# A change to a kernel

A Trainium2 kernel in Tile. Each change is traced through the code before it is run; then its result is given, and at the end why.

## The inputs

From the reference program:

~~~python
D_MODEL = 1024
BATCH = 1
SEQ = 256
DEPTH = 2
MEM_LEN = 256
NORM_EPS = 1e-6
D_FF = 2816
A_HEADS = 8
A_HEAD_DIM = 64
A_WIDTH = A_HEADS * A_HEAD_DIM
A_RANK_W = 64
A_RANK_A = 64
A_RANK_G = 128
A_LN_EPS = 64e-5
B_HEADS = 8
B_QK_DIM = 64
B_V_DIM = 128
B_QK_WIDTH = B_HEADS * B_QK_DIM
B_V_WIDTH = B_HEADS * B_V_DIM
B_CHUNK = 128
B_GN_EPS = 1e-5
ROPE_BASE = 10000.0
X_HEADS = 4
X_HEAD_DIM = D_MODEL // X_HEADS
A_SHIFT_SIZES = (A_WIDTH, A_WIDTH, A_WIDTH, A_RANK_W, A_RANK_A, A_RANK_G)
A_SHIFT_WIDTH = sum(A_SHIFT_SIZES)
B_SIZES = (B_QK_WIDTH, B_QK_WIDTH, B_V_WIDTH, B_V_WIDTH)
B_IN_WIDTH = sum(B_SIZES)
IN_WIDTH = A_SHIFT_WIDTH + B_IN_WIDTH + 2 * D_MODEL
kernel_name = "hybrid_rwkv7_retention_macaron"
~~~

The reference program's inputs, by name, type and shape:

~~~text
x: float32 [1, 256, 1024]
mem: float32 [1, 256, 1024]
positions: int32 [1, 256]
norm_g: float32 [2, 4, 1024]
ffn_w_in: float32 [2, 2, 1024, 5632]
ffn_w_out: float32 [2, 2, 2816, 1024]
mix_w_in: float32 [2, 1024, 6912]
mix_gate_b: float32 [2, 2, 1024]
shift_mu: float32 [2, 1792]
a_w0: float32 [2, 512]
a_w_up: float32 [2, 64, 512]
a_a0: float32 [2, 512]
a_a_up: float32 [2, 64, 512]
a_g_up: float32 [2, 128, 512]
a_k_k: float32 [2, 512]
a_k_a: float32 [2, 512]
a_r_k: float32 [2, 8, 64]
a_ln: float32 [2, 2, 512]
b_gn: float32 [2, 1024]
w_branch_a: float32 [2, 512, 1024]
w_branch_b: float32 [2, 1024, 1024]
mix_w_out: float32 [2, 1024, 1024]
mem_norm: float32 [2, 1024]
cross_w_q: float32 [2, 1024, 1024]
cross_w_kv: float32 [2, 1024, 2048]
cross_w_o: float32 [2, 1024, 1024]
final_norm: float32 [1024]
~~~

## The kernel

This version passes the check below. Parts that the changes do not touch are left out, as marked.

~~~python
import math
from collections import deque
from contextlib import ExitStack
import numpy as np
import concourse.bass as bass
import concourse.tile as tile
from concourse import bacc, mybir
F32 = mybir.dt.float32
F32R = mybir.dt.float32r
I32 = mybir.dt.int32
AF = mybir.ActivationFunctionType
ALU = mybir.AluOpType
AX = mybir.AxisListType
P = 128
D = 1024
DFF = 2816
DEPTH = 2
CDEC = math.exp(-0.5)
MAGIC = 12582912.0
def make_consts():
    f = np.float32
    i = np.arange(P)
# ... lines 23 to 49 left out
    for _ in range(4):
# ... lines 51 to 53 left out
        e -= 12
    c["freq"] = np.broadcast_to(np.concatenate([fr, fr]).astype(f), (P, 64)).copy()
    c["_pieces"] = pieces
    x0 = np.zeros((P, 16, 32), f)
# ... lines 58 to 63 left out
    def __init__(s):
        s.t = math.inf
class Em:
    def __init__(s):
        s.now = 0.0
        s.tasks = []
        s.n = 0
        s.idle = 0.0
    def spawn(s, gen, prio):
        s.n += 1
        s.tasks.append([s.now, prio, s.n, gen])
    def rt(s, t):
        return t[0].t if isinstance(t[0], Event) else t[0]
    def run(s):
        while s.tasks:
            best = None
            nxt = math.inf
            for t in s.tasks:
                r = s.rt(t)
                if r <= s.now:
                    if best is None or (t[1], t[2]) < (best[1], best[2]):
                        best = t
                else:
                    nxt = min(nxt, r)
            if best is None:
                assert nxt < math.inf, ("stuck", [(t[1], t[3].__name__) for t in s.tasks])
                s.idle += nxt - s.now
                s.now = nxt
                continue
            try:
                y = next(best[3])
            except StopIteration:
                s.tasks.remove(best)
                continue
            best[0] = y if isinstance(y, Event) else s.now + y
class Slots:
    def __init__(s, pool, n, prefix, shape):
        s.pool, s.prefix, s.shape = pool, prefix, shape
        s.free_ = deque(range(n))
        s.used = {}
        s.low = n
        s.names = {}
    def alloc(s, name, dtype=F32, shape=None):
        assert s.free_, (s.prefix, "exhausted", sorted(x[1] for x in s.used.values()))
        i = s.free_.popleft()
        s.low = min(s.low, len(s.free_))
        t = s.pool.tile(list(shape or s.shape), dtype, name=name, tag=f"{s.prefix}{i}")
        s.used[id(t)] = (i, name, t)
        return t
    def free(s, *ts):
        for t in ts:
            i, _, _ = s.used.pop(id(t))
            s.free_.append(i)
class Weights:
    def __init__(s, k, bufs):
        s.k, s.bufs = k, bufs
        s.seq, s.tiles = [], {}
        s.loaded = s.taken = s.done_ = 0
    def fill(s, n=99):
        while s.loaded < min(len(s.seq), s.done_ + min(n, s.bufs)):
            s.tiles[s.loaded] = s.k.load_w(*s.seq[s.loaded][1:])
            s.loaded += 1
    def next(s, key):
        assert s.seq[s.taken][0] == key, (s.seq[s.taken][0], key)
        s.fill()
        t = s.tiles.pop(s.taken)
        s.taken += 1
        return t
    def done(s, n=1):
        s.done_ += n
        s.fill()
class K:
    NW = 7
    NRAW = 5
    NA = 49
    T_XG, T_W = 57000.0, 6000.0
    def __init__(s, ctx, tc, A):
        s.tc, s.nc, s.A = tc, tc.nc, A
        nc = s.nc
        ep = ctx.enter_context
        s.em = Em()
        s.const = ep(tc.tile_pool(name="const", bufs=1))
        s.rawp = ep(tc.tile_pool(name="raw", bufs=s.NRAW))
        s.wp = ep(tc.tile_pool(name="wp", bufs=s.NW))
        s.sm = ep(tc.tile_pool(name="sm", bufs=2))
        s.up = ep(tc.tile_pool(name="up", bufs=1))
        s.dram = ep(tc.tile_pool(name="dram", bufs=1, space=bass.MemoryType.DRAM))
        s.ar = Slots(ep(tc.tile_pool(name="ar", bufs=1)), s.NA, "a", (P, 512))
        s.ps = Slots(ep(tc.tile_pool(name="ps", bufs=1, space=bass.MemoryType.PSUM)), 8, "p", (P, 512))
        s.W = Weights(s, s.NW)
        s.setup()
        c = s.const
        s.hT = c.tile([P, 8, 256], F32, name="hT")
        s.gcol = c.tile([P, 112], F32, name="gcol")
        nc.scalar.dma_start(s.gcol, A["gcol"])
        nc.sync.dma_start(s.hT[:, 0:2, :], A["xT"][:, 0:2, :])
        s.ident = c.tile([P, P], F32, name="ident")
        nc.gpsimd.dma_start(s.ident, A["ident"])
        s.cols = c.tile([P, 8], F32, name="cols")
        nc.gpsimd.dma_start(s.cols, A["cols"])
        s.nhalf = c.tile([P, 8], F32, name="nhalf")
        nc.gpsimd.memset(s.nhalf, -0.5)
        s.ones = c.tile([P, P], F32, name="ones")
        nc.gpsimd.memset(s.ones, 1.0)
        s.onesr = c.tile([P, P], F32R, name="onesr")
        nc.gpsimd.tensor_copy(s.onesr, s.ones)
        s.cumr = c.tile([P, P], F32R, name="cumr")
        s.masks = c.tile([P, 2, P], I32, name="masks")
        s.gam = c.tile([P, 2, 2, 8], F32, name="gam")
        s.rot = [c.tile([P, 64], F32, name=f"rot{t}") for t in range(2)]
        s.S0 = c.tile([P, 4, P], F32, name="S0")
    def mm(s, out, l, r, start, stop):
        s.nc.tensor.matmul(out, l, r, start=start, stop=stop)
        n = 1
        for d in r.shape[1:]:
            n *= d
        s.em.now += n * 0.4225 if r.dtype == F32R else max(212.0, n * 1.68)
    def mm3(s, out, ah, al, bh, bl, start, stop):
        s.mm(out, ah, bh, start, False)
        s.mm(out, ah, bl, False, False)
        s.mm(out, al, bh, False, stop)
    def tr(s, out, src):
        s.nc.tensor.transpose(out, src, s.ident)
        s.em.now += 110.0
    def hp(s, gen):
        while True:
            with s.tc.high_priority():
                try:
                    y = next(gen)
                except StopIteration:
                    return
            yield y
    def psneed(s, n):
        while len(s.ps.free_) < n:
            yield 250.0
    def arneed(s, n):
        while len(s.ar.free_) < n:
            yield 250.0
    def split(s, hi, lo, src):
        s.nc.scalar.activation(hi, src, AF.Copy)
        s.nc.vector.tensor_tensor(lo, src, hi.bitcast(F32), ALU.subtract)
    def row(s, ap, name):
        t = s.ar.alloc(name)
        s.nc.gpsimd.dma_start(t, ap.partition_broadcast(P))
        return t
    def load_w(s, view, n, c):
        nc = s.nc
        raw = s.rawp.tile([P, n, c], F32, name="raw", tag="raw")
        wh = s.wp.tile([P, n, c], F32R, name="wh", tag="wh")
        wl = s.wp.tile([P, n, c], F32R, name="wl", tag="wl")
        if s.W.loaded == 0:
            for k in range(n):
                nc.sync.dma_start(raw[:, k:k + 1], view[:, k:k + 1])
            for k in range(n):
                s.split(wh[:, k], wl[:, k], raw[:, k])
            return wh, wl
        nc.sync.dma_start(raw, view)
        s.split(wh, wl, raw)
        return wh, wl
    def pow_(s, out, src, n):
        s.nc.gpsimd.tensor_tensor(out, src, s.nhalf[:, :n], ALU.pow)
    def stats(s, src, n, eps):
        nc = s.nc
        sq = s.ar.alloc("sq0"), s.ar.alloc("sq1")
        ss = s.sm.tile([P, 2], F32, name="ss", tag="ss")
        for i in range(2):
            nc.scalar.activation(sq[i], src[i], AF.Square, accum_out=ss[:, i:i + 1])
        s.ar.free(*sq)
        x = s.sm.tile([P, 1], F32, name="sx", tag="sx")
        nc.vector.tensor_tensor(x, ss[:, 0:1], ss[:, 1:2], ALU.add)
        nc.vector.tensor_scalar(x, x, 1.0 / n, eps, ALU.mult, ALU.add)
        r = s.sm.tile([P, 1], F32, name="rstd", tag="rstd")
        s.pow_(r, x, 1)
        return r
    def wcols(s, key, dram, c0, c):
        v = dram[:, c0:c0 + c].rearrange("(k p) f -> p k f", p=P)
        n = v.shape[1]
        step = 2 if c > 256 else 4
        for k in range(0, n, step):
            s.W.seq.append((key, v[:, k:k + step, :], min(step, n - k), c))
    def wrows(s, key, dram, r0, r):
        v = dram[r0:r0 + r, :].rearrange("(k p) f -> p k f", p=P)
        for k in range(r // P):
            s.W.seq.append((key, v[:, k:k + 1, :], 1, D))
    def unit(s, X, key, K, c, ps):
        k = 0
        while k < K:
            wh, wl = s.W.next(key)
            for j in range(wh.shape[1]):
                if X == s.Xu:
                    yield s.ev_u[k // 2]
                for t in range(2):
                    s.mm3(ps[t][:, :c], *X(t, k), wh[:, j, :], wl[:, j, :], k == 0, k == K - 1)
                yield 0
                k += 1
            s.W.done()
    def unit_k(s, X, key, K, nc_, ps):
        k = 0
        while k < K:
            wh, wl = s.W.next(key)
            for j in range(wh.shape[1]):
                if X == s.Xt:
                    yield s.ev_u[k // 2]
                xh, xl = X(k)
                for c in range(nc_):
                    o = ps[c // 2][:, c % 2 * 256:c % 2 * 256 + 256]
                    cs = slice(c * P, (c + 1) * P)
# ... lines 271 to 275 left out
    def acc_t(s, X, key, k0, nk, acc, start):
        for k in range(nk):
            wh, wl = s.W.next(key)
            xh, xl = X(k0 + k)
            for c in range(8):
                cs = slice(c * P, (c + 1) * P)
                s.mm3(acc[c // 2][:, c % 2 * 256:c % 2 * 256 + 256], wh[:, 0, cs], wl[:, 0, cs], xh, xl,
                      start and k == 0 and c % 2 == 0, False)
                if c % 2:
                    yield 0
            s.W.done()
# ... lines 287 to 300 left out
    def acc_chunk(s, X, key, k0, nk, acc, start):
        for k in range(nk):
            wh, wl = s.W.next(key)
            xh, xl = X(k0 + k)
            for t in range(2):
                tok = slice(t * P, (t + 1) * P)
                for n in range(2):
                    cs = slice(n * 512, n * 512 + 512)
                    s.mm3(acc[t][n], xh[:, tok], xl[:, tok], wh[:, 0, cs], wl[:, 0, cs], start and k == 0, False)
                yield 0
            s.W.done()
# ... lines 312 to 325 left out
    def new_u(s, l, i):
        uh = s.uh = s.up.tile([P, 8, 256], F32R, name="uh", tag="uh")
        ul = s.ul = s.up.tile([P, 8, 256], F32R, name="ul", tag="ul")
        s.gi = (l * 4 + i) * 8
        s.ev_u = [Event() for _ in range(4)]
        s.ev_st = Event()
        s.Xu = lambda t, k: (uh[:, k, t * P:(t + 1) * P], ul[:, k, t * P:(t + 1) * P])
        s.Xt = lambda k: (uh[:, k, :], ul[:, k, :])
    def prep(s, j):
        with s.tc.high_priority():
            s.prep_u(2 * j)
            s.prep_u(2 * j + 1)
        if s.tail[1] in (0, 3):
            s.prep_ss(j, 12549.0, 5000.0, s.nc.vector)
        else:
            s.prep_ss(j, 6435.0, 3483.0, s.nc.vector)
    def prep_u(s, k):
        nc = s.nc
        g = s.gcol[:, s.gi + k:s.gi + k + 1]
        nc.scalar.activation(s.uh[:, k, :], s.hT[:, k, :], AF.Copy, scale=g)
        nc.vector.scalar_tensor_tensor(s.ul[:, k, :], s.hT[:, k, :], g, s.uh[:, k, :].bitcast(F32), ALU.mult, ALU.subtract)
    def prep_ss(s, j, early, wait, eng):
# ... lines 348 to 350 left out
        with s.tc.high_priority():
# ... lines 352 to 356 left out
            if j == 3:
                eng.tensor_tensor(s.ss[:, 0, :], s.ss[:, 0, :], s.ss[:, 1, :], ALU.add)
                s.em.spawn(s.norm(s.ss, s.ev_st, early, wait), 1)
        s.ev_u[j].t = s.em.now + 3990.0
    def norm(s, ss, ev, early, wait):
        nc = s.nc
# ... lines 363 to 368 left out
        x = s.sm.tile([P, 2], F32, name="rx", tag="rx")
        dh = s.ar.alloc("diagh", F32R, (P, 256))
        dl = s.ar.alloc("diagl", F32R, (P, 256))
        rb = s.sm.tile([P, 256], F32, name="rb", tag="rb")
        hf = s.sm.tile([P, 2], F32, name="rhf", tag="rhf")
        r = s.sm.tile([P, 2], F32, name="rst", tag="rst")
# ... lines 375 to 393 left out
        s.ps.free(b)
        s.rb = rb.unsqueeze(1).broadcast_to([P, 2, 256])
        ev.t = s.em.now + 947.0
    def start(s):
        nc = s.nc
# ... lines 399 to 413 left out
        for j in range(4):
            s.prep_ss(j, 11414.0, 6590.0, nc.gpsimd)
            s.ev_u[j].t = 0.0
    def hl(s, src, name):
        hi = s.ar.alloc(name + "h", F32R, (P, 2, 256))
        lo = s.ar.alloc(name + "l", F32R, (P, 2, 256))
        s.split(hi, lo, src.rearrange("p (c t) -> p c t", c=2))
        return hi, lo
    def pair(s, name):
        return [(s.ar.alloc(name + "h", F32R, (P, 2, 256)), s.ar.alloc(name + "l", F32R, (P, 2, 256))) for _ in range(2)]
    def pairs(s, pr):
        return lambda k: tuple(x[:, k % 2, :] for x in pr[k // 2])
    def transp(s, src, t, pr):
        b = s.ps.alloc("tp")
        for i in range(4):
            s.tr(b[:, i * P:(i + 1) * P], src[:, i * P:(i + 1) * P])
        bv = b.rearrange("p (a t) -> p a t", a=4)
        for j in range(2):
            hi, lo = (x[:, :, t * P:(t + 1) * P] for x in pr[j])
            s.split(hi, lo, bv[:, 2 * j:2 * j + 2, :])
        s.ps.free(b)
    def ffn_w(s, l, f):
        win, wout = s.A["ffn_w_in"][l, f], s.A["ffn_w_out"][l, f]
        prev = None
        for c0 in range(0, DFF, 512):
            c = min(512, DFF - c0)
            s.wcols("g", win, c0, c)
            s.wcols("u", win, DFF + c0, c)
            if prev is not None:
                s.wrows("o", wout, prev, 512)
            prev = c0
        s.wrows("o", wout, prev, DFF - prev)
    def ffn(s):
# ... lines 447 to 451 left out
        if end:
            s.em.spawn(s.h_tok(), 5)
        for c0 in range(0, DFF, 512):
            c = min(512, DFF - c0)
# ... lines 456 to 491 left out
            if pend:
# ... lines 493 to 497 left out
                X = s.pairs(pend)
# ... lines 499 to 508 left out
        X = s.pairs(pend)
# ... lines 510 to 545 left out
    def setup(s):
        for l in range(DEPTH):
            s.ffn_w(l, 0)
            s.mix_w(l)
            s.cross_w(l)
            s.ffn_w(l, 1)
    def main(s):
        s.phases = [(l, i) for l in range(DEPTH) for i in range(4)]
        s.new_u(0, 0)
        s.start()
        for n, (l, i) in enumerate(s.phases):
            s.tail = s.phases[n + 1] if n + 1 < len(s.phases) else None
            if i == 1:
                yield from s.mix(l)
            elif i == 2:
                yield from s.cross(l)
            else:
                yield from s.ffn()
    def next_norm(s):
        s.new_u(*s.tail)
# ... lines 566 to 581 left out
    def mix_w(s, l):
        A = s.A
# ... lines 584 to 587 left out
        s.wcols("av", win, 1024, 512)
        s.wcols("bq", win, 1792, 512)
        s.wcols("bk", win, 2304, 512)
        for n in range(2):
            s.wcols("bv", win, 2816 + 512 * n, 512)
        for n in range(2):
            s.wcols("bg", win, 3840 + 512 * n, 512)
        for n in range(2):
            s.wcols("gA", win, 4864 + 512 * n, 512)
        for n in range(2):
            s.wcols("gB", win, 5888 + 512 * n, 512)
        for n in range(2):
            s.wcols("brB", A["w_branch_b"][l], 512 * n, 512)
        for n in range(2):
            s.wcols("xk", A["cross_w_kv"][l], 512 * n, 512)
        s.wcols("xv", A["cross_w_kv"][l], D, 512)
        for n in range(2):
            s.wcols("brA", A["w_branch_a"][l], 512 * n, 512)
        s.wrows("mo", A["mix_w_out"][l], 0, D)
    def evac(s, ps, name, free=True):
        out = []
        for t in range(2):
            z = s.ar.alloc(name)
            s.nc.scalar.activation(z, ps[t], AF.Copy, scale=s.rst[t])
            s.ps.free(ps[t])
            out.append(z)
        return out
    def col(s, i, p0=0, p1=P):
        return s.cols[p0:p1, i:i + 1]
    def mix(s, l):
        nc, A = s.nc, s.A
        em = s.em
        X = s.Xu
        def two():
            yield from s.psneed(2)
            return [s.ps.alloc("z"), s.ps.alloc("z")]
        smu = A["shift_mu"][l]
        rows = {n: s.row(a, n) for n, a in (("muk", smu[512:1024]), ("kkr", A["a_k_k"][l]), ("kar", A["a_k_a"][l]),
                                            ("mur", smu[0:512]), ("muv", smu[1024:1536]))}
        ps = yield from two()
        yield from s.unit(X, "lo", 8, 256, ps)
        if l == 0:
            cum = s.ar.alloc("cum")
            nc.gpsimd.dma_start(cum[:, 0:P], A["cum"])
            nc.gpsimd.tensor_copy(s.cumr, cum[:, 0:P])
            s.ar.free(cum)
            nc.gpsimd.dma_start(s.masks, A["masks"])
            nc.gpsimd.dma_start(s.gam, A["gam"])
            nc.gpsimd.memset(s.S0, 0.0)
        R = s.R = {"rows": rows}
        for n in ("w", "a", "k", "r", "v", "bq", "bk", "bv", "ya", "yb", "S0", "sol", "gv", "bon"):
            R["ev_" + n] = Event()
        em.spawn(s.hp(s.rw_low(l, ps)), 3)
        ps = yield from two()
        yield from s.unit(X, "ak", 8, 512, ps)
        yield s.ev_st
        em.spawn(s.hp(s.rw_k(l, s.evac(ps, "zk"))), 3)
        ps = yield from two()
        yield from s.unit(X, "ar", 8, 512, ps)
        em.spawn(s.rw_r(l, s.evac(ps, "zr")), 3)
        ps = yield from two()
        yield from s.unit(X, "av", 8, 512, ps)
        em.spawn(s.rw_v(l, s.evac(ps, "zv")), 3)
        em.spawn(s.hp(s.rw_chain(l)), 2)
        for nm, q in (("bq", 0), ("bk", 1)):
            ps = yield from two()
            yield from s.unit(X, nm, 8, 512, ps)
            em.spawn(s.ret_rot(nm, q, ps), 4)
        R["bv"] = [[], []]
        for n in range(2):
            ps = yield from two()
            yield from s.unit(X, "bv", 8, 512, ps)
            s.ret_v(s.evac(ps, "bv"))
        R["ev_bv"].t = em.now + 4150.0
        em.spawn(s.ret_chain(l), 4)
        R["bg"] = [[], []]
        for n in range(2):
            ps = yield from two()
            yield from s.unit(X, "bg", 8, 512, ps)
            s.ret_g(l, n, ps)
        R["ev_gv"].t = em.now + 14163.0
        thA = yield from s.gates(l, "gA", 0, two)
        s.ev_mem = Event()
        em.spawn(s.mem_prep(l), 5)
        thB = yield from s.gates(l, "gB", 1, two)
        yield R["ev_yb"]
        yb = R["yb"][0] + R["yb"][1]
        pv = lambda x: x.rearrange("p (c t) -> p c t", c=2)
        for n in range(2):
            ps = yield from two()
            yield from s.unit_k(s.pairs(yb), "brB", 8, 4, ps)
            for i in range(2):
                m = thB[n * 2 + i]
                nc.vector.scalar_tensor_tensor(m, m, 1.0, pv(ps[i]), ALU.add, ALU.mult)
                s.ps.free(ps[i])
        for x in yb:
            s.ar.free(*x)
        yield s.ev_mem
# ... lines 686 to 696 left out
        yield R["ev_ya"]
        ya = R["ya"]
        mT = []
        evm = [Event(), Event()]
        for n in range(2):
            ps = yield from two()
            yield from s.unit_k(s.pairs(ya), "brA", 4, 4, ps)
            with s.tc.high_priority():
                for i in range(2):
# ... lines 706 to 714 left out
                    mT.append((hi, lo))
        for x in ya:
            s.ar.free(*x)
        Xm = s.pairs(mT)
# ... lines 719 to 739 left out
    def rw_low(s, l, ps):
        nc, A, R = s.nc, s.A, s.R
        v, act = nc.vector, nc.scalar
        mu = s.sm.tile([P, 3], F32, name="mul", tag="mul")
# ... lines 744 to 750 left out
        nc.gpsimd.dma_start(up[2], A["a_g_up"][l])
        nr = (65, 65, P)
        uh, ul = ([s.ar.alloc(n, F32R, (P, 512)) for _ in range(3)] for n in ("uph", "upl"))
        for i, n in enumerate(nr):
            s.split(uh[i][0:n], ul[i][0:n], up[i][0:n])
        s.ar.free(*up)
# ... lines 757 to 790 left out
        lh, ll = ([s.ar.alloc(n, F32R, (P, 256)) for _ in range(3)] for n in ("lth", "ltl"))
        for i, n in enumerate(nr):
            s.split(lh[i][0:n], ll[i][0:n], lt[i][0:n, 0:256])
        s.ar.free(*lt)
        yield 11153.0
        tw, twr, R["ta"], R["g"] = [], [], [], []
        tm = s.ar.alloc("tm")
        for t in range(2):
            tok = slice(t * P, (t + 1) * P)
            yield from s.psneed(3)
            b = [s.ps.alloc("low") for _ in range(3)]
            for i, n in enumerate(nr):
                s.mm3(b[i], lh[i][0:n, tok], ll[i][0:n, tok], uh[i][0:n], ul[i][0:n], True, True)
            w = s.ar.alloc("tw")
            act.activation(w, b[0], AF.Tanh, scale=0.5)
            tw.append(w)
            o = slice(64 - 64 * t, P - 64 * t)
            act.activation(tm[o], b[0][o], AF.Tanh, scale=0.5)
            wh, wl = (s.ar.alloc(n, F32R, (P, 512)) for n in ("twh", "twl"))
            s.split(wh, wl, w)
# ... lines 811 to 818 left out
        s.ar.free(*uh, *ul, *lh, *ll)
        R["ev_a"].t = s.em.now + 1151.0
        yield 13071.0
        E = R["E"] = [[], []]
# ... lines 823 to 825 left out
        for b in range(4):
            s.mm(pd[:, b * P:(b + 1) * P], tm[:, b * P:(b + 1) * P], s.ones, True, True)
        s.ar.free(tm)
        R["dsc"] = s.sm.tile([P, 4], F32, name="dsc", tag="dsce")
        act.activation(R["dsc"], pd[:, 0:4 * P:P], AF.Exp, scale=-hc, bias=s.col(3))
        s.ps.free(pd)
        for t in range(2):
# ... lines 833 to 844 left out
            E[t] = e
        R["ev_w"].t = s.em.now + 4387.0
    def shift(s, z):
        nc = s.nc
        zs = [s.ar.alloc("zs") for _ in range(2)]
        nc.gpsimd.memset(zs[0][0:1, :], 0.0)
        q = nc.sync
        q.dma_start(zs[1][0:1, :], z[0][127:128, :])
        for t in range(2):
            q.dma_start(zs[t][1:113, :], z[t][0:112, :])
            q.dma_start(zs[t][113:128, :], z[t][112:127, :])
        return zs
    def shift_mix(s, z, zs, mu):
        v = s.nc.vector
        for t in range(2):
            v.tensor_tensor(zs[t], zs[t], z[t], ALU.subtract)
            v.tensor_tensor(zs[t], zs[t], mu, ALU.mult)
            v.tensor_tensor(z[t], z[t], zs[t], ALU.add)
            s.ar.free(zs[t])
        s.ar.free(mu)
    def heads(s, ap):
        return ap.rearrange("p (h d) -> p h d", h=8)
    def bc(s, ap, n):
        return ap.unsqueeze(2).broadcast_to([P, ap.shape[1], n])
    def red8(s, src, name, nh=8):
        o = s.sm.tile([P, nh], F32, name=name, tag=name)
        s.nc.vector.tensor_reduce(o, src.rearrange("p (h d) -> p h d", h=nh), AX.X, ALU.add)
        return o
    def rw_k(s, l, k):
        nc, A, R = s.nc, s.A, s.R
# ... lines 875 to 879 left out
        for t in range(2):
# ... lines 881 to 885 left out
            s.ar.free(sq)
            v.tensor_scalar(ss, ss, 1e-24, None, ALU.max)
            rn = s.sm.tile([P, 8], F32, name="krn", tag="krn")
            s.pow_(rn, ss, 8)
# ... lines 890 to 905 left out
        T = R["T"] = [{}, {}]
        R["be"], R["ka"] = [], []
        for t in range(2):
            E = R["E"][t]
# ... lines 910 to 919 left out
        for t in range(2):
            for nm, src in (("al", kk[t]), ("be", R["be"][t]), ("ka", R["ka"][t])):
                yield from s.psneed(1)
                T[t][nm] = s.tr4(src, nm + "T")
            s.ar.free(kk[t])
        s.ar.free(R["be"][1], R["ka"][1])
        R["ev_k"].t = s.em.now + 1580.0
    def tr4(s, src, name):
        b = s.ps.alloc("tp")
        for i in range(4):
            s.tr(b[:, i * P:(i + 1) * P], src[:, i * P:(i + 1) * P])
        o = s.ar.alloc(name, F32, (P, 4, P))
        s.nc.scalar.activation(o, b.rearrange("p (a t) -> p a t", a=4), AF.Copy)
        s.ps.free(b)
        return o
    def rw_r(s, l, r):
        nc, A, R = s.nc, s.A, s.R
        v = nc.vector
        s.shift_mix(r, s.shift(r), R["rows"]["mur"])
        yield R["ev_w"]
        R["bon"] = []
        q = []
        for t in range(2):
# ... lines 943 to 949 left out
        for t in range(2):
# ... lines 951 to 954 left out
            s.ar.free(q[t])
        R["ev_r"].t = s.em.now + 2436.0
        yield R["ev_sol"]
        rk = s.row(A["a_r_k"][l].rearrange("h d -> (h d)"), "rk")
        for t in range(2):
            v.tensor_tensor(r[t], r[t], rk, ALU.mult)
            v.tensor_tensor(r[t], r[t], R["kp"][t], ALU.mult)
            R["bon"].append(s.red8(r[t], "bon"))
            s.ar.free(r[t], R["kp"][t])
        s.ar.free(rk)
        R["ev_bon"].t = s.em.now
    def rw_v(s, l, z):
        nc, A, R = s.nc, s.A, s.R
# ... lines 968 to 971 left out
        yield R["ev_bon"]
        ln0 = s.row(A["a_ln"][l, 0], "ln0")
        ln1 = s.row(A["a_ln"][l, 1], "ln1")
        R["C1"], R["G1"], R["v"] = [], [], []
        c1 = []
        for t in range(2):
            c1.append(s.ar.alloc("C1"))
            v.tensor_tensor(s.heads(c1[t]), s.heads(z[t]), s.bc(R["bon"][t], 64), ALU.mult)
            m = s.red8(z[t], "vm")
            v.tensor_scalar(m, m, 1.0 / 64, None, ALU.mult)
            v.tensor_tensor(s.heads(z[t]), s.heads(z[t]), s.bc(m, 64), ALU.subtract)
            R["v"].append(z[t])
        R["ev_v"].t = s.em.now + 6091.0
        for t in range(2):
            g = R["g"][t]
            v.tensor_tensor(c1[t], c1[t], ln1, ALU.add)
            v.tensor_tensor(c1[t], c1[t], g, ALU.mult)
            v.tensor_tensor(g, g, ln0, ALU.mult)
            R["C1"].append(c1[t])
            R["G1"].append(g)
        s.ar.free(ln0, ln1)
    def scores(s, lT, rT):
        b = [s.ps.alloc("sc") for _ in range(2)]
        for pr in range(4):
            for q in range(2):
                o = 64 * q
                s.mm(b[q][:, pr * P:(pr + 1) * P], lT[o:o + 64, pr, :], rT[o:o + 64, pr, :], True, True)
        return b
    def mask_evac(s, out, b, m):
        i32 = lambda x: x.bitcast(I32)
        x = b.rearrange("p (h t) -> p h t", h=4) if len(m.shape) == 3 else b.rearrange("p (h c t) -> p h c t", h=2, c=2)
        s.nc.vector.tensor_tensor(i32(out), i32(x), m, ALU.bitwise_and)
        s.ps.free(b)
    def rw_chain(s, l):
        nc, A, R, em = s.nc, s.A, s.R, s.em
        v, act = nc.vector, nc.scalar
        yield R["ev_k"]
        T = R["T"]
        U = [None, None]
        ug = s.dram.tile([64, 32, 32], F32, name="ug", tag="ug")
        xg = s.dram.tile([64, 32, 32], F32, name="xg", tag="xg")
        ugv = ug.rearrange("(t a q b) i j -> t b i q a j", t=2, a=4, q=2)
        for t in range(2):
            yield from s.psneed(2)
            b = s.scores(T[t]["be"], T[t]["al"])
            U[t] = [s.ar.alloc("U", F32, (P, 4, P)) for q in range(2)]
            for q in range(2):
                act.activation(U[t][q], b[q].rearrange("p (h t) -> p h t", h=4), AF.Copy)
                s.ps.free(b[q])
            for k in range(4):
                for q in range(2):
                    nc.sync.dma_start(ugv[t, k][:, q], U[t][q][32 * k:32 * k + 32, :, 32 * k:32 * k + 32])
            yield 970.0
        us = [s.ar.alloc("us", F32, (P, 16, 32)) for _ in range(2)]
        xs = s.ar.alloc("xs", F32, (P, 16, 32))
        tm = s.ar.alloc("tm", F32, (P, 16, 32))
        nc.gpsimd.dma_start(xs, A["x0"])
        nc.gpsimd.tensor_tensor(tm[:, 0:2, 0:29], xs[:, 0:2, 2:3].broadcast_to([P, 2, 29]),
                                xs[:, 2:3, 3:32].broadcast_to([P, 2, 29]), ALU.mult)
        for i in range(2):
            for q in range(2):
                nc.sync.dma_start(us[i][q * 64:(q + 1) * 64], ug[:, 16 * i:16 * i + 16, :])
        for k in range(31):
            nr, w = k // 2 + 1, 31 - k
            row = us[k // 16][:, k % 16:k % 16 + 1, k + 1:32].broadcast_to([P, nr, w])
            xc = xs[:, 0:nr, k:k + 1].broadcast_to([P, nr, w])
            nc.gpsimd.tensor_tensor(tm[:, 0:nr, 0:w], xc, row, ALU.mult)
            nc.gpsimd.tensor_tensor(xs[:, 0:nr, k + 1:32], xs[:, 0:nr, k + 1:32], tm[:, 0:nr, 0:w], ALU.add)
        xgv = xg.rearrange("p (r q) j -> q p r j", q=2)
        for q in range(2):
            nc.gpsimd.dma_start(xgv[q], xs[q * 64:(q + 1) * 64])
        R["ev_sol"].t = em.now
        t_sol = em.now
        KQ, QB = ([[None, None], [None, None]] for _ in range(2))
        yield R["ev_r"]
        def late(t):
            al, q, ka = (T[t][n] for n in ("al", "q", "ka"))
            yield from s.psneed(2)
            yield from s.arneed(2)
            b = s.scores(T[t]["be"], q)
            s.ar.free(T[t]["be"])
            for o in range(2):
                QB[t][o] = s.ar.alloc("S", F32, (P, 4, P))
                s.mask_evac(QB[t][o], b[o], s.masks[:, 1:2, :].broadcast_to([P, 4, P]))
            yield from s.arneed(6)
            kh, kl = (s.ar.alloc(n, F32R, (P, 4, P)) for n in ("kh", "kl"))
            s.split(kh, kl, ka)
            s.ar.free(ka)
            mv = [[s.ar.alloc(n, F32R, (P, 2, 2, P)) for n in ("mh", "ml")] for _ in range(2)]
            for i in range(2):
                for c, x in enumerate((al, q)):
                    s.split(mv[i][0][:, :, c, :], mv[i][1][:, :, c, :], x[:, 2 * i:2 * i + 2, :])
            if t == 0:
                s.ar.free(al, q)
            KQ[t][:] = [], []
            for i in range(2):
                yield 1776.0
                yield from s.psneed(2)
                yield from s.arneed(2)
                b = [s.ps.alloc("sc") for _ in range(2)]
                for pr in range(2):
                    for n, (x, y) in enumerate(((kh, 0), (kh, 1), (kl, 0))):
                        for o in range(2):
                            p0, p1 = 64 * o, 64 * o + 64
                            s.mm(b[o][:, pr * 256:pr * 256 + 256], x[p0:p1, 2 * i + pr, :],
                                 mv[i][y][p0:p1, pr].rearrange("p c t -> p (c t)"), n == 0, n == 2)
                s.em.now -= 650.0
                for o in range(2):
                    x = s.ar.alloc("S", F32, (P, 2, 2, P))
                    s.mask_evac(x, b[o], s.masks.unsqueeze(1).broadcast_to([P, 2, 2, P]))
                    KQ[t][o].append(x)
            s.ar.free(kh, kl, *mv[0], *mv[1])
            yield 5258.0
        yield from late(0)
        yield R["ev_v"]
        kq = lambda t, hd, c: KQ[t][hd % 2][hd // 4][:, hd // 2 % 2, c, :]
        hs = lambda x, hd: x[:, hd * 64:hd * 64 + 64]
        ps2 = lambda x, pr: x[:, pr * P:pr * P + P]
        W = []
        def r_sum(t):
            vc = R["v"][t]
            b = s.ps.alloc("R")
            for hd in range(8):
                if t == 1 and hd % 2 == 0:
                    s.mm(ps2(b, hd // 2), T[1]["al"][:, hd // 2, :], s.S0[:, hd // 2, :], True, False)
                s.mm(hs(b, hd), kq(t, hd, 0), hs(vc, hd), t == 0, t == 0 or hd % 2 == 1)
            rr = s.ar.alloc("R")
            act.activation(rr, b, AF.Copy)
            s.ps.free(b)
            return rr
        def inv():
            yield max(0.0, t_sol + s.T_XG - em.now)
            yield from s.arneed(3)
            s.ar.free(tm, xs, *us)
            xgw = xg.rearrange("(t h k) i j -> t k i h j", t=2, k=4)
            for t in range(2):
                W.append(s.ar.alloc("W", F32, (P, 8, 64)))
                nc.gpsimd.memset(W[t], 0.0)
                for k in range(4):
                    o = 32 * (k % 2)
                    q = nc.sync if k % 2 else nc.scalar
                    s.tc.keep_in_program_order(q.dma_start(W[t][32 * k:32 * k + 32, :, o:o + 32], xgw[t, k]))
            xq = s.ar.alloc("XQ", F32, (P, 16, 32))
            yield s.T_W
            for t in range(2):
                v.transpose(xq[:, 8 * t:8 * t + 8, :], W[t][:, :, 0:32])
            yield 3500.0
            for f in range(2):
                yield from s.psneed(2)
                b = [s.ps.alloc("iv") for _ in range(2)]
                for t in range(2):
                    for hd in range(8):
                        n = 8 * t + hd
                        for g in range(2):
                            a0, a1, b1 = 64 * g, 64 * g + 32, 64 * g + 64
                            if f == 0:
                                s.mm(b[g][a1:b1, n * 32:n * 32 + 32], U[t][hd % 2][a0:a1, hd // 2, a1:b1], xq[a0:a1, n, :], True, True)
                            else:
                                s.mm(b[g][a0:a1, n * 32:n * 32 + 32], xq[a1:b1, n, :], W[t][a1:b1, hd, 32:64], True, True)
                em.now -= 32 * 160.0
                if f == 0:
                    act.activation(xq[32:64], b[0][32:64].rearrange("p (a j) -> p a j", j=32), AF.Copy)
                    v.tensor_copy(xq[96:128], b[1][96:128].rearrange("p (a j) -> p a j", j=32))
                else:
                    for t in range(2):
                        act.activation(W[t][0:32, :, 32:64], b[0][0:32, 256 * t:256 * t + 256].rearrange("p (a j) -> p a j", j=32), AF.Copy)
                        v.tensor_copy(W[t][64:96, :, 32:64], b[1][64:96, 256 * t:256 * t + 256].rearrange("p (a j) -> p a j", j=32))
                s.ps.free(*b)
                yield 4000.0
            s.ar.free(xq)
        yield from s.psneed(1)
        r0 = r_sum(0)
        yield from late(1)
        yield from inv()
        for t in range(2):
            vc = R["v"][t]
            if t:
                yield 3000.0
                yield from s.psneed(1)
            rr = r_sum(1) if t else r0
# ... lines 1152 to 1173 left out
            if t == 0:
                yield from s.psneed(1)
                b = s.ps.alloc("St")
                for pr in range(4):
                    s.mm(ps2(b, pr), ps2(R["be"][0], pr), ps2(sa, pr), True, False)
                    s.mm(ps2(b, pr), ps2(R["ka"][0], pr), ps2(vc, pr), False, True)
                bv = b.rearrange("p (a i) -> p a i", a=4)
                for o in (0, 64):
                    dsc = R["dsc"][o:o + 64, :].unsqueeze(2).broadcast_to([64, 4, 64])
                    v.tensor_tensor(s.S0[o:o + 64, :, o:o + 64], bv[o:o + 64, :, o:o + 64], dsc, ALU.mult)
                s.ps.free(b)
                s.ar.free(R["be"][0], R["ka"][0])
            yield from s.psneed(1)
            b = s.ps.alloc("Y")
            for hd in range(8):
                if t == 1 and hd % 2 == 0:
                    s.mm(ps2(b, hd // 2), T[1]["q"][:, hd // 2, :], s.S0[:, hd // 2, :], True, False)
                s.mm(hs(b, hd), QB[t][hd % 2][:, hd // 2, :], hs(sa, hd), t == 0, False)
                s.mm(hs(b, hd), kq(t, hd, 1), hs(vc, hd), False, t == 0 or hd % 2 == 1)
# ... lines 1193 to 1198 left out
            rn = s.sm.tile([P, 8], F32, name="yrn", tag="yrn")
# ... lines 1200 to 1204 left out
            s.ar.free(sa, vc, R["G1"][t], R["C1"][t], *QB[t], *KQ[t][0], *KQ[t][1])
            em.spawn(s.ya_tr(t, y), 2)
            if t == 0:
                pass
    def ya_tr(s, t, y):
        yield 12753.0
        yield from s.psneed(1)
        if t == 0:
            s.R["ya"] = s.pair("yaT")
        s.transp(y, t, s.R["ya"])
        s.ar.free(y)
        if t == 1:
            s.R["ev_ya"].t = s.em.now + 4002.0
    def ret_rot(s, nm, q, ps):
        nc, R = s.nc, s.R
        v = nc.vector
        x = []
        for t in range(2):
            gm = s.sm.tile([P, 8], F32, name="gm", tag="gm" + nm)
            v.tensor_scalar(gm, s.gam[:, t, q, :], s.rst[t], None, ALU.mult)
            a, b = s.ar.alloc("ra"), s.ar.alloc("rb")
            z = ps[t].rearrange("p (x d) -> p x d", d=32)
            av, bv = (y.rearrange("p (x d) -> p x d", d=32) for y in (a, b))
            sin = s.rot[t][:, 0:32].unsqueeze(1).broadcast_to([P, 16, 32])
            cos = s.rot[t][:, 32:64].unsqueeze(1).broadcast_to([P, 16, 32])
            v.tensor_tensor(av, z, cos, ALU.mult)
            v.tensor_tensor(bv, z, sin, ALU.mult)
            s.ps.free(ps[t])
            a4, b4 = (y.rearrange("p (h e d) -> p h e d", e=2, d=32) for y in (a, b))
# ... lines 1234 to 1239 left out
        R[nm] = []
        for t in range(2):
            yield from s.psneed(1)
            R[nm].append(s.tr4(x[t], nm + "T"))
            s.ar.free(x[t])
        R["ev_" + nm].t = s.em.now + 1567.0
    def ret_v(s, z):
        nc, R = s.nc, s.R
        v = nc.vector
        for t in range(2):
            m = s.red8(z[t], "bvm", 4)
            v.tensor_scalar(m, m, 1.0 / 128, None, ALU.mult)
            zv = z[t].rearrange("p (h d) -> p h d", h=4)
            v.tensor_tensor(zv, zv, s.bc(m, 128), ALU.subtract)
            R["bv"][t].append(z[t])
    def ret_g(s, l, n, ps):
        nc, R = s.nc, s.R
        gn = s.row(s.A["b_gn"][l, n * 512:(n + 1) * 512], "gn")
        for t in range(2):
            th = s.ar.alloc("bg")
            nc.scalar.activation(th, ps[t], AF.Tanh, scale=s.rhf[t])
            nc.vector.scalar_tensor_tensor(th, th, 1.0, ps[t], ALU.add, ALU.mult)
            s.ps.free(ps[t])
            nc.vector.scalar_tensor_tensor(th, th, s.rhf[t], gn, ALU.mult, ALU.mult)
            R["bg"][t].append(th)
        s.ar.free(gn)
    def ret_chain(s, l):
        nc, R, em = s.nc, s.R, s.em
        v, act = nc.vector, nc.scalar
        yield R["ev_bq"]
        yield R["ev_bk"]
        qT, kT = R["bq"], R["bk"]
        R["yb"] = [None, None]
        yield R["ev_bv"]
        S = {}
        for (ks, qt) in ((0, 0), (0, 1), (1, 1)):
# ... lines 1276 to 1278 left out
            for q in range(2):
                o = s.ar.alloc("rS", F32, (P, 4, P))
                if ks == qt:
                    s.mask_evac(o, b[q], s.masks[:, 1:2, :].broadcast_to([P, 4, P]))
                else:
                    act.activation(o, b[q].rearrange("p (h t) -> p h t", h=4), AF.Copy)
# ... lines 1285 to 1289 left out
        for hf in range(2):
            ys = []
            for t in range(2):
                yield from s.psneed(1)
                b = s.ps.alloc("O")
                for i in range(4):
                    hd = hf * 4 + i
                    for ks in range(t + 1):
                        s.mm(b[:, i * P:(i + 1) * P], S[ks, t, hd % 2][:, hd // 2, :], R["bv"][ks][hf][:, i * P:(i + 1) * P], ks == 0, ks == t)
                y = s.ar.alloc("yb")
                act.activation(y, b, AF.Square)
                ss = s.red8(y, "bss", 4)
                v.tensor_scalar(ss, ss, 1.0 / 128, 1e-5, ALU.mult, ALU.add)
                rn = s.sm.tile([P, 4], F32, name="brn", tag="brn")
# ... lines 1304 to 1306 left out
                ys.append(y)
            s.ar.free(R["bv"][0][hf], R["bv"][1][hf])
            em.spawn(s.yb_tr(hf, ys), 4)
        s.ar.free(*S.values())
    def yb_tr(s, hf, ys):
        R = s.R
# ... lines 1313 to 1317 left out
        yield 9400.0
        R["yb"][hf] = s.pair("ybT")
        for t in range(2):
            yield from s.psneed(1)
            s.transp(ys[t], t, R["yb"][hf])
            s.ar.free(ys[t])
        if hf == 1:
            R["ev_yb"].t = s.em.now + 711.0
    def cross_w(s, l):
        A = s.A
        for n in range(2):
            s.wcols("xq", A["cross_w_q"][l], 512 * n, 512)
        s.wcols("xv", A["cross_w_kv"][l], D + 512, 512)
        s.wrows("xo", A["cross_w_o"][l], 0, D)
    def mem_t(s):
# ... lines 1333 to 1349 left out
        x = s.sm.tile([P, 2], F32, name="mx", tag="rx")
        r = s.sm.tile([P, 2], F32, name="mr", tag="rhf")
# ... lines 1352 to 1369 left out
        s.rbm = s.dram.tile([P, 256], F32, name="rbmd", tag="rbmd")
        nc.sync.dma_start(s.rbm, x)
        s.ar.free(x)
    def mem_prep(s, l):
# ... lines 1374 to 1380 left out
        for j in range(4):
            m = s.ar.alloc("mem", F32, (P, 2, 256))
            nc.sync.dma_start(m, s.A["memT"][:, 2 * j:2 * j + 2, :])
            nc.vector.tensor_tensor(m, m, rbm.unsqueeze(1).broadcast_to([P, 2, 256]), ALU.mult)
            yield 3000.0
            for i in range(2):
# ... lines 1387 to 1391 left out
        s.ar.free(rbm)
        s.ev_mem.t = s.em.now + 3000.0
    def mem_v(s, n):
        mh, ml = s.memT
        Xv = lambda t, k: (mh[k // 2][:, k % 2, t * P:(t + 1) * P], ml[k // 2][:, k % 2, t * P:(t + 1) * P])
        yield from s.psneed(2)
        ps = [s.ps.alloc("z"), s.ps.alloc("z")]
        yield from s.unit(Xv, "xv", 8, 512, ps)
        for mb in range(2):
            s.vv[mb][n] = s.hl(ps[mb], "xv")
            s.ps.free(ps[mb])
    def cross(s, l):
        nc, em = s.nc, s.em
# ... lines 1405 to 1411 left out
        for n in range(2):
# ... lines 1413 to 1418 left out
            if n == 0:
                yield s.ev_st
                x = s.sm.tile([P, 2], F32, name="xsc", tag="xsc")
                for t in range(2):
                    nc.vector.tensor_scalar(x[:, t:t + 1], s.rst[t], 1.0 / 16, None, ALU.mult)
                sc = [x[:, t:t + 1] for t in range(2)]
            em.spawn(s.x_scores(n, qT, kT, sc, pT, evp[n]), 2)
        em.spawn(s.x_out(0, pT, vv, oT, evp[0], evo[0]), 2)
        yield from s.mem_v(1)
        em.spawn(s.x_out(1, pT, vv, oT, evp[1], evo[1]), 2)
        s.ar.free(*s.memT[0], *s.memT[1])
        yield evo[0]
# ... lines 1431 to 1439 left out
    def x_scores(s, n, qT, kT, sc, pT, ev):
# ... lines 1441 to 1444 left out
        for t in range(2):
            yield from s.psneed(1)
            b = s.ps.alloc("xs")
            bv = b.rearrange("p (h m) -> p h m", h=2)
            for i in range(2):
                hd = 2 * n + i
                for j in range(2):
                    s.mm3(bv[:, i, :], *(x[:, j, t * P:(t + 1) * P] for x in qT[hd]), *(x[:, j, :] for x in kT[hd]), j == 0, j == 1)
            mx = s.sm.tile([P, 2], F32, name="xmx", tag="xmx")
            v.tensor_reduce(mx, bv, AX.X, ALU.max)
            nb = s.sm.tile([P, 2], F32, name="xnb", tag="xnb")
            v.tensor_scalar(nb, mx, sc[t], -1.0, ALU.mult, ALU.mult)
            e = s.ar.alloc("xp")
            sm = s.sm.tile([P, 2], F32, name="xsm", tag="xsm")
            for i in range(2):
                act.activation(e[:, i * 256:(i + 1) * 256], bv[:, i, :], AF.Exp, scale=sc[t], bias=nb[:, i:i + 1], accum_out=sm[:, i:i + 1])
            s.ps.free(b)
            r = s.sm.tile([P, 2], F32, name="xr", tag="xr")
# ... lines 1463 to 1470 left out
        for t in range(2):
            yield from s.psneed(1)
            s.transp(p[t], t, pT[2 * n:2 * n + 2])
            s.ar.free(p[t])
        ev.t = s.em.now + 2455.0
    def x_out(s, n, pT, vv, oT, evp, ev):
        yield evp
        yield 3002.0
        for i in range(2):
            hd = 2 * n + i
            yield from s.psneed(1)
            b = s.ps.alloc("xo")
            bv = b.rearrange("p (d t) -> p d t", d=2)
            for db in range(2):
                for mb in range(2):
                    s.mm3(bv[:, db, :], *(x[:, i, db * P:db * P + P] for x in vv[mb][n]),
                          *(x[:, mb, :] for x in pT[hd]), mb == 0, mb == 1)
            s.ar.free(*pT[hd])
            oT[hd] = s.hl(b, "oT")
            s.ps.free(b)
        s.ar.free(*vv[0][n], *vv[1][n])
        ev.t = s.em.now + 616.0
    def rotary(s):
        nc = s.nc
# ... lines 1495 to 1501 left out
        pi = s.sm.tile([P, 2], I32, name="pi", tag="pi", bufs=1)
        nc.gpsimd.dma_start(pi, s.A["positions"][0].rearrange("(t p) -> p t", p=P))
        pf = s.sm.tile([P, 2], F32, name="pf", tag="pf", bufs=1)
# ... lines 1505 to 1511 left out
        def red(x):
            v.tensor_scalar(y, x, MAGIC, MAGIC, ALU.add, ALU.subtract)
            v.tensor_tensor(x, x, y, ALU.subtract)
# ... lines 1515 to 1529 left out
        red(f)
        v.tensor_scalar(f, f, 0.4999999, -0.4999999, ALU.min, ALU.max)
        for t in range(2):
            nc.scalar.activation(s.rot[t], f[:, t * 64:(t + 1) * 64], AF.Sin, scale=2 * math.pi)
        s.ar.free(u, u2)
def body(ctx, tc, A, pieces):
    k = K(ctx, tc, A)
    k.pieces = pieces
    k.em.spawn(k.main(), 9)
    k.em.spawn(k.rotary(), 8)
    k.em.spawn(k.mem_t(), 8)
    with tc.manual_schedule(engines={k.nc.tensor.engine}):
        k.em.run()
    return k
_INS = ("positions", "ffn_w_in", "ffn_w_out", "mix_w_in", "shift_mu",
        "a_w0", "a_w_up", "a_a0", "a_a_up", "a_g_up", "a_k_k", "a_k_a", "a_r_k", "a_ln", "b_gn",
        "w_branch_a", "w_branch_b", "mix_w_out", "cross_w_q", "cross_w_kv", "cross_w_o", "final_norm")
def laid_out(inputs):
    tr = lambda a: np.asarray(a)[0].T.reshape(8, P, 256).transpose(1, 0, 2)
    cols = [np.asarray(inputs[n]).reshape(-1, P).T for n in ("norm_g", "mix_gate_b", "mem_norm")]
    return {"xT": tr(inputs["x"]), "memT": tr(inputs["mem"]), "gcol": np.concatenate(cols, 1)}
def kernel(**inputs):
# ... lines 1552 to 1556 left out
    for group in ({n: inputs[n] for n in _INS}, laid_out(inputs), consts):
        for n, a in group.items():
            a = np.ascontiguousarray(a)
            arrays[f"in_{n}"] = a
            A[n] = nc.dram_tensor(f"in_{n}", a.shape, mybir.dt.from_np(a.dtype), kind="ExternalInput").ap()
    A["out"] = nc.dram_tensor("out_0", (1, 256, D), F32, kind="ExternalOutput").ap()
# ... lines 1563 to 1568 left out
~~~

## The check

Each version is built for the chip and then run in the instruction-level simulator with its race detector on. The run must end, and the outputs must be finite and agree with the reference within bounds. A version can fail by a data race, a semaphore race, a deadlock, NaN or inf, wrong values, a read of memory that it has not written, or a refusal by the build. The simulator fills memory that was never written with NaN and refuses most reads of bytes that still belong to an earlier tile. Tile gives a tile its slot at its first write; tiles of one tag take their slots in the order in which the code first writes them, while other ready work may be reordered; a deadlock over slots is found when the kernel is built.

## Change 1, to the kernel above

~~~diff
--- before.py
+++ after.py
@@ -142,6 +142,7 @@
         nc = s.nc
         ep = ctx.enter_context
         s.em = Em()
+        s.pows = []
         s.const = ep(tc.tile_pool(name="const", bufs=1))
         s.rawp = ep(tc.tile_pool(name="raw", bufs=s.NRAW))
         s.wp = ep(tc.tile_pool(name="wp", bufs=s.NW))
@@ -221,7 +222,11 @@
         s.split(wh, wl, raw)
         return wh, wl
     def pow_(s, out, src, n):
-        s.nc.gpsimd.tensor_tensor(out, src, s.nhalf[:, :n], ALU.pow)
+        i = s.nc.gpsimd.tensor_tensor(out, src, s.nhalf[:, :n], ALU.pow)
+        s.pows.append((s.em.now, i))
+    def behind(s, ins, other):
+        s.tc.add_manual_dep(ins.ins, other.ins.name, mybir.DependencyInfo(
+            mybir.DependencyClass.NoSync, mybir.DependencyReason.DATA), reason="behind")
     def stats(s, src, n, eps):
         nc = s.nc
         sq = s.ar.alloc("sq0"), s.ar.alloc("sq1")
@@ -1031,15 +1036,23 @@
         for i in range(2):
             for q in range(2):
                 nc.sync.dma_start(us[i][q * 64:(q + 1) * 64], ug[:, 16 * i:16 * i + 16, :])
-        for k in range(31):
-            nr, w = k // 2 + 1, 31 - k
-            row = us[k // 16][:, k % 16:k % 16 + 1, k + 1:32].broadcast_to([P, nr, w])
-            xc = xs[:, 0:nr, k:k + 1].broadcast_to([P, nr, w])
-            nc.gpsimd.tensor_tensor(tm[:, 0:nr, 0:w], xc, row, ALU.mult)
-            nc.gpsimd.tensor_tensor(xs[:, 0:nr, k + 1:32], xs[:, 0:nr, k + 1:32], tm[:, 0:nr, 0:w], ALU.add)
-        xgv = xg.rearrange("p (r q) j -> q p r j", q=2)
-        for q in range(2):
-            nc.gpsimd.dma_start(xgv[q], xs[q * 64:(q + 1) * 64])
+        def solve():
+            yield 13400.0
+            for k in range(31):
+                nr, w = k // 2 + 1, 31 - k
+                row = us[k // 16][:, k % 16:k % 16 + 1, k + 1:32].broadcast_to([P, nr, w])
+                xc = xs[:, 0:nr, k:k + 1].broadcast_to([P, nr, w])
+                i = nc.gpsimd.tensor_tensor(tm[:, 0:nr, 0:w], xc, row, ALU.mult)
+                old = [x for x in s.pows if x[0] <= em.now - 4000.0]
+                if old:
+                    s.behind(i, old[-1][1])
+                nc.gpsimd.tensor_tensor(xs[:, 0:nr, k + 1:32], xs[:, 0:nr, k + 1:32], tm[:, 0:nr, 0:w], ALU.add)
+                yield 1160.0
+            xgv = xg.rearrange("p (r q) j -> q p r j", q=2)
+            for q in range(2):
+                nc.gpsimd.dma_start(xgv[q], xs[q * 64:(q + 1) * 64])
+            s.ar.free(tm, xs, *us)
+        em.spawn(s.hp(solve()), 2)
         R["ev_sol"].t = em.now
         t_sol = em.now
         KQ, QB = ([[None, None], [None, None]] for _ in range(2))
@@ -1102,7 +1115,6 @@
         def inv():
             yield max(0.0, t_sol + s.T_XG - em.now)
             yield from s.arneed(3)
-            s.ar.free(tm, xs, *us)
             xgw = xg.rearrange("(t h k) i j -> t k i h j", t=2, k=4)
             for t in range(2):
                 W.append(s.ar.alloc("W", F32, (P, 8, 64)))
~~~

### Trace

1. Hunks in order.
- `__init__`: adds the Python list `s.pows`.
- `pow_`: keeps the returned instruction and appends `(s.em.now, i)`. `behind` wraps `add_manual_dep` with a NoSync edge.
- `rw_chain`: the 31-trip GpSimd loop, the two writes of `xg` and the free of `tm, xs, *us` move into a generator `solve`, spawned through `hp` at priority 2. It yields 13400.0 first and 1160.0 after each trip. Each multiply may get an edge to an earlier pow.
- `inv`: loses `s.ar.free(tm, xs, *us)`.
- No pool, tag or shape changes. Buffers touched: `us`, `xs`, `tm` (SBUF slots `a*`) and the DRAM tile `xg`.

2. Names and operands. `solve` closes over `us`, `xs`, `tm`, `xg`, `nc` and `em`, all bound before the spawn; `i`, `q`, `k` and `row` are its own. `tm` and `xs` are not rebound in the printed lines before `inv` finishes (lines 1152 to 1173 come later). At k=0, `nr=1, w=31`: `xs[:,0:1,0:1]` broadcasts against `us[0][:,0:1,1:32]`. At k=15, `nr=8, w=16`. At k=30, `nr=16, w=1`, using `us[1][:,14:15,31:32]`. These are the old operands, all in SBUF, so the rule that GpSimd cannot touch PSUM is met.

3. Do consecutive GpSimd ops stay safe? The Trainium skill's GPSIMD page warns that consecutive Pool instructions are no barrier between the Q7 cores. Each multiply and add reads the same partitions it writes, so one core handles both, and Tile tracks the read after write on `xs` and `tm`. Later gaps between trips only let other Pool work in. Closed.

4. Can the new edge form a cycle? `s.behind(i, old[-1][1])` goes from the new multiply to a pow already in `s.pows`. A pow is appended when it is emitted, so the target always precedes `i` in program order, whatever `em.now -= 650.0` does to the stamps. Both are on GpSimd, so no semaphore is needed. Every dependency of that pow, its `sm` slots included, is also earlier. All new edges point backward, so no cycle follows from them. The `.ins` attribute is not defined in the printed lines; nothing printed contradicts it.

5. Slots. Formerly `inv` passed `arneed(3)` and then freed four slots. Now `solve` frees the same four once, after its own last uses. Nothing else frees them, so `used.pop` does not fail twice. A reuse is a new tile on the same tag, which Tile orders behind the earlier accessors.

6. Who writes `xg`, and is the write traced before the read? Formerly the writes `nc.gpsimd.dma_start(xgv[q], ...)` preceded `t_sol = em.now` in straight-line code, so every schedule of tasks had them before `q.dma_start(W[t]..., xgw[t, k])`. Now they come after a run of relative yields. The reader waits only on `yield max(0.0, t_sol + s.T_XG - em.now)` and `arneed(3)`. No event joins the two: `R["ev_sol"].t = em.now` is set at the spawn and `inv` does not wait on it. The order rests on estimated time.

7. The nominal sum: 13400 + 31 × 1160 = 49360, which is 7640 below 57000. With undisturbed time this closes. Are the yields absolute, though? `best[0] = ... s.now + y` is relative to the moment the task runs, so each late wake-up is kept.

8. How late is one wake-up? `main` at priority 9 runs `unit`: per `yield 0` it issues two `mm3`, six matmuls with 512 F32R columns, 6 × 512 × 0.4225 = 1298 ns. `run` cannot interrupt a step. `solve` yields at T and is ready at T+1160; `main` runs one step to T+1298; `solve` runs then. A trip therefore costs 1298, not 1160. First trips: the start is late by up to 1298, say 14050 on average; then 15348, 16646. Middle trip k=15: about 33500. The last yield after k=30: 14050 + 31 × 1298 = 54288. The margin is now about 2700.

9. What else advances `em.now` in that window? A foreign step shorter than 1160 followed by a `main` step adds its whole length to one trip; a longer one replaces the `main` step.
- `late(1)`: two bodies of 12 × 108 − 650 ≈ 648, about 1296 extra.
- `ret_chain`, spawned with the `bv` results: three score sets of 8 × 215 = 1720, each about 422 over 1298. Its O groups, taken as separate steps, are 4 × 215 = 860 for t=0 (extra 860, twice) and 1720 for t=1 (extra 422, twice).
- `yb_tr`: four `transp` of 4 × 110 = 440, extra up to 440 each.
The sum is up to about 1266 + 1720 + 844 + 1760 + 1296 ≈ 6900, against 2700. Trips that fall while `main` waits in `psneed` cost less, and parts of `ret_chain` are left out, so this is an estimate.

10. Does this work fall in the window? `main` follows `bk` with two `bv` and two `bg` units, 10388 each. `rw_chain` waits for `ev_k`, which follows the long yields of `rw_low` (11153 and 13071 among them), so `t_sol` lies near the `bk` or `bv` units. `ret_chain` starts its work no earlier than 4150 after the second `bv`, and after `ev_bk` too, which likely still puts most of it before `t_sol + 57000`. Parts of `rw_low` and `rw_k` are left out, so the exact offset cannot be formed.

11. Could the reader be late as well? After `late(0)`, `ev_v` is about 6 µs past `ev_bon`, which needs only `ev_sol` and `ev_r`. `late(1)` is about 2 × 1776 + 5258 plus its matmuls. `inv` is reached around 25000 to 30000 after `t_sol`, so its yield lands on 57000. `late(1)` has just returned six slots through `s.ar.free(kh, kl, *mv[0], *mv[1])`, so `arneed(3)` is unlikely to hold it. On a tie, `rw_chain` has the smaller `n` and goes before `solve`.

12. Consequence where the reader overtakes. In layer 0, the loads into `W` read `xg` before any instruction that writes it has been traced. Tile sees no earlier writer and makes no wait; the bytes are unwritten DRAM, which the simulator fills with NaN. That is a read of memory never written. The dependency tracker cannot mend it, because program order itself is reversed.

13. Weighing. The operands, edges and slot frees hold. The riskiest new access is the read of `xg` by `W`, closed only by `t_sol + s.T_XG`, a time bound and not an event. The nominal margin of 7640 shrinks to about 2700 from `main`'s step length alone, and the other tasks' steps plausibly exceed it. The forecast is a read of unwritten memory, with a real chance that the estimated times leave the order intact.

Verdict before the run: it reads memory that it has not written, or goes out of bounds (chance of passing: 45 in 100).

### Result

The version produced NaN or inf.

~~~text
NonfiniteError: xg_3347 has 8192 nan elements, 100%
~~~

## Trying a fix

Step 12, resting on steps 6 and 8, found this fault. `xg_3347` is the DRAM tile `xg`; 8192 = 8 × 32 × 32 elements is one `xgw[t, k]` load into `W`, and 100% NaN fits a read emitted before `solve` emits the `xgv[q]` writes.

~~~diff
--- before.py
+++ after.py
@@ -1037,4 +1037,5 @@
             for q in range(2):
                 nc.sync.dma_start(us[i][q * 64:(q + 1) * 64], ug[:, 16 * i:16 * i + 16, :])
+        ev_xg = Event()
         def solve():
             yield 13400.0
@@ -1048,9 +1049,10 @@
                     s.behind(i, old[-1][1])
                 nc.gpsimd.tensor_tensor(xs[:, 0:nr, k + 1:32], xs[:, 0:nr, k + 1:32], tm[:, 0:nr, 0:w], ALU.add)
-                yield 1160.0
+                yield max(0.0, t_sol + 13400.0 + 1160.0 * (k + 1) - em.now)
             xgv = xg.rearrange("p (r q) j -> q p r j", q=2)
             for q in range(2):
                 nc.gpsimd.dma_start(xgv[q], xs[q * 64:(q + 1) * 64])
             s.ar.free(tm, xs, *us)
+            ev_xg.t = em.now
         em.spawn(s.hp(solve()), 2)
         R["ev_sol"].t = em.now
@@ -1115,4 +1117,5 @@
         def inv():
             yield max(0.0, t_sol + s.T_XG - em.now)
+            yield ev_xg
             yield from s.arneed(3)
             xgw = xg.rearrange("(t h k) i j -> t k i h j", t=2, k=4)
~~~

`inv` cannot emit a load of `xg` until `solve` has emitted both writes, so Tile sees the writer first. Trips timed from `t_sol` no longer add up their late wake-ups: `solve` should end near 49360, before 57000, so the event should seldom delay `inv` or hold its slots longer. The remaining risk is the changed order in which `a*` slots are freed, and a second fault behind the NaN, such as in the new pow edges. Chance of passing: 85 in 100.

The patched version passed the check.

The pass confirms that `W` now reads `xg` after its writes; the patched version was not run on a chip. The event cures the fault by itself in the code's logic. The timing from `t_sol` only keeps the estimates close, and no run tested either hunk alone. Nothing of the change is given up: `inv` waits longer only where `solve` is late. The run does not show how often that happens.

## Why change 1 failed

The rule, from the code: a relative yield on the emitter's clock orders nothing between two generators, and Tile by itself makes a load wait only for a write already emitted. Formerly the writes stood before `t_sol = em.now` in straight-line code of the same generator, which protected the load.

A chip would be harmed (not run): in this program order the load precedes its only producers, so `W` gets old DRAM bytes.

The trace in hindsight. Steps 6 to 8 decided it: no event joins reader and writer, and the delays add up; step 12 followed that to unwritten `xg`. The result settles the overrun that step 13 left open. The patched version keeps `s.behind` and the moved free, so the doubt of step 4 about `.ins` and the slot reuse of step 5 brought no failure there.

Step 9 is false in "The sum is up to about ... 6900": it takes the four O groups as separate steps, but `psneed(1)` yields only while no bank is free, so they run in one step (5160 − 1298 = 3862 extra), and it leaves out the `scores` of `late(1)` and `r_sum(0)`, so by the step's own rule it is about 8200 or more. That rule is also false for `rw_chain` in "a longer one replaces the `main` step": as step 11 says, `rw_chain` goes before `solve` on a tie, so a step of it that comes ready during a `main` step adds its whole length. Step 10 is false in "10388 each": 8 × 6 × 512 × 0.4225 is about 10383.

Step 11 is unsound in "`late(1)` has just returned six slots": that free stands before `yield 5258.0`, and `arneed(3)` comes only after the wait to `t_sol + s.T_XG`, so other tasks can take the slots in between.

Steps 9 and 10 rested on left-out lines, and step 11's "around 25000 to 30000" is an estimate.

To carry over. When a producer moves out of straight-line code into a cooperatively scheduled generator, check that the consumer waits on an event set after the write, or that the code puts the write first in some other way. Relative yields accumulate every late wake-up, so a nominal time margin does not order the two.
